# A change to a kernel

A Trainium2 kernel in raw Bass. Each change is traced through the code before it is run; then its result is given, and at the end why.

## The inputs

From the reference program:

~~~python
D_MODEL = 1024
BATCH = 1
SEQ = 1024
DEPTH = 1
DEC_BATCH = 8
DEC_SEQ = 4
PAST_LEN = 8192
PAGE_SIZE = 128
MIX_WIDTH = D_MODEL
POOL_WIDTH = MIX_WIDTH // 2
CONV_WIDTH = MIX_WIDTH - POOL_WIDTH
POOL_WINDOWS = (2, 4, 8, 16)
N_POOL_GROUPS = len(POOL_WINDOWS)
POOL_GROUP = POOL_WIDTH // N_POOL_GROUPS
POOL_STATE = max(POOL_WINDOWS) - 1
CONV_KERNEL = 31
CONV_STATE = CONV_KERNEL - 1
N_IN = POOL_WIDTH + 2 * CONV_WIDTH
PEER_HEADS = 8
PEER_KEY_DIM = 256
PEER_HALF = PEER_KEY_DIM // 2
N_KEYS = 128
N_EXPERTS = N_KEYS * N_KEYS
PEER_TOPK = 16
PEER_BLOCK = 128
N_MOD = 6
EPS = 1e-6
kernel_name = 'hybrid_pool_conformer_peer_adaln_step'
_drawn_inputs = setup_inputs
def setup_inputs(seed: int = 0) -> dict:
    key = jax.random.key(seed)
    ks = jax.random.split(key, 24)
    f32 = jnp.float32
    nrm = lambda k, shp, s: (jax.random.normal(k, shp, f32) * s).astype(f32)
    D = D_MODEL
    return {
        'x_prompt': nrm(ks[0], (BATCH, SEQ, D), 1.0),
        'x_sample': nrm(ks[1], (DEC_BATCH, DEC_SEQ, D), 1.0),
        'state_pool': nrm(ks[2], (DEPTH, DEC_BATCH, POOL_STATE, POOL_WIDTH), 1.0),
        'state_conv': nrm(ks[3], (DEPTH, DEC_BATCH, CONV_STATE, CONV_WIDTH), 0.5),
        'c_prompt': nrm(ks[4], (BATCH, D), 1.0),
        'c_sample': nrm(ks[5], (DEC_BATCH, D), 1.0),
        'w_ada': nrm(ks[6], (DEPTH, D, N_MOD * D), 0.5 * D ** -0.5),
        'b_ada': nrm(ks[7], (DEPTH, N_MOD * D), 0.02),
        'g_norm1': 1.0 + nrm(ks[8], (DEPTH, D), 0.05),
        'g_norm2': 1.0 + nrm(ks[9], (DEPTH, D), 0.05),
        'w_in': nrm(ks[10], (DEPTH, D, N_IN), D ** -0.5),
        'b_in': nrm(ks[11], (DEPTH, N_IN), 0.02),
        'w_pool': nrm(ks[12], (DEPTH, N_POOL_GROUPS, POOL_GROUP, POOL_GROUP), POOL_GROUP ** -0.5),
        'pool_scale': 1.0 + nrm(ks[13], (DEPTH, POOL_WIDTH), 0.1),
        'conv_w': nrm(ks[14], (DEPTH, CONV_KERNEL, 1, CONV_WIDTH), CONV_KERNEL ** -0.5),
        'conv_b': nrm(ks[15], (DEPTH, CONV_WIDTH), 0.02),
        'ln_g': 1.0 + nrm(ks[16], (DEPTH, CONV_WIDTH), 0.05),
        'ln_b': nrm(ks[17], (DEPTH, CONV_WIDTH), 0.02),
        'w_out': nrm(ks[18], (DEPTH, MIX_WIDTH, D), MIX_WIDTH ** -0.5),
        'b_out': nrm(ks[19], (DEPTH, D), 0.02),
        'w_query': nrm(ks[20], (DEPTH, D, PEER_HEADS * PEER_KEY_DIM), D ** -0.5),
        'sub_keys': nrm(ks[21], (DEPTH, PEER_HEADS, 2, N_KEYS, PEER_HALF), PEER_HALF ** -0.5),
        'u_table': nrm(ks[22], (DEPTH, N_EXPERTS, D), D ** -0.5),
        'v_table': nrm(ks[23], (DEPTH, N_EXPERTS, D), PEER_HEADS ** -0.5),
        'g_final': 1.0 + nrm(jax.random.fold_in(key, 99), (D,), 0.05),
    }
def setup_inputs(seed=0):
    import zlib
    import numpy as np
    out = dict(_drawn_inputs(seed))
    spreads = {}
    factors = {'g_norm2': 4.178,
     'b_in': 2.816,
     'pool_scale': 2.735,
     'conv_b': 8.0,
     'ln_g': 6.482,
     'ln_b': 21.447,
     'b_out': 6.887}
    for name, (base, spread) in spreads.items():
        noise = np.random.default_rng([zlib.crc32(name.encode()), seed]).standard_normal(out[name].shape)
        drawn = base * np.exp(spread * noise) if base else spread * noise
        out[name] = __import__('jax').numpy.asarray(drawn.astype(out[name].dtype))
    for name, factor in factors.items():
        out[name] = (out[name] * factor).astype(out[name].dtype)
    return out
~~~

## The kernel

This version passes the check below. Parts that the changes do not touch are left out, as marked.

~~~python
from contextlib import ExitStack
import concourse.bass as bass
from concourse import mybir
F32 = mybir.dt.float32
U32 = mybir.dt.uint32
ALU = mybir.AluOpType
ACT = mybir.ActivationFunctionType
AX = mybir.AxisListType.X
P = 128
D = 1024
KC = D // P
T = 1024
NB = T // P
NS = 8
TS = 4
S = NS * TS
NT = T + S
NR = 1 + NS
G = 4
WIN = [2, 4, 8, 16]
PS = 15
CK = 31
CS = CK - 1
# ... lines 24 to 28 left out
HALF = 512
CH = 4
NCH = P // CH
NSG = S // 4
PARTS = 4
PK = H * K // PARTS
PIECES = 6
NU = 6
NV = 6
RING = 3
LAST = NB - 1
SB = NB
GROUPS = [[0, 1], [2, 3, 4], [5, 6, 7, SB]]
# ... lines 42 to 46 left out
MAXN = MAXP + S
W_IN, W_OUT, W_Q = (2, 1, 0), (0, 1), (0, 1, 2, 3)
HK = KC // 2
def group_tiles(g):
    out = [("in", g, m, h) for m in range(3) for h in range(2)]
    out += [("out", g, n, i, h) for n in range(len(PASSES[g])) for i in range(2) for h in range(2)]
    return out + [("q", g, q, h) for q in range(PARTS) for h in range(2)]
HEAD = [t for t in group_tiles(0) if t[0] == "in"]
TAIL = [t for t in group_tiles(0) if t[0] != "in"]
TILES = [("ada", n, h) for n in range(4) for h in range(2)] + HEAD + [("ada", n, h) for n in range(4, 10) for h in range(2)]
TILES += [t for t in TAIL if t[0] == "out" or t[2] == 0] + [("ada", n, h) for n in (10, 11) for h in range(2)]
TILES += [t for t in TAIL if t[0] == "q" and t[2]]
FIRST = len(TILES)
# ... lines 60 to 66 stand in the diff
Q_NO = {t: i for i, t in enumerate(t for t in TILES if t[0] == "q")}
def rows(b):
    return P if b < NB else S
SCORES = [(part, b) for bs in GROUPS for part in range(PARTS) for b in bs]
# ... lines 71 to 73 left out
TOPS = [(part, b) for b in range(NB + 1) for part in range(PARTS)]
TOP_NO = {x: i for i, x in enumerate(TOPS)}
def query_steps(g):
    out = []
    for part in range(PARTS):
# ... lines 79 to 84 left out
def top_steps(todo):
    out = []
    for i, x in enumerate(todo):
        was = todo[i - 1:i]
        out += [("top", *x, 0)] + [("exp", *w) for w in was] + [("top", *x, 1), ("top", *x, 2)] + [("nrm", *w) for w in was]
        out += [("turn", w[1]) for w in was if w[0] == PARTS - 1] + [("top", *x, i) for i in range(3, PIECES)]
    return out + [("gap", 1), ("exp", *todo[-1]), ("gap", 1), ("nrm", *todo[-1]), ("turn", todo[-1][1])]
def mixer_steps(g):
    bs = GROUPS[g]
    out = [("state",), ("gap", 1)] if SB in bs else []
# ... lines 95 to 97 left out
    out += [("gap", 2)] if SB in bs else []
# ... lines 99 to 102 left out
    for n, bl in enumerate(PASSES[g]):
# ... lines 104 to 110 left out
        if SB in bl:
            out += [("gap", 4), ("norm", SB), ("gap", 2), ("turn2", SB)]
# ... lines 113 to 115 left out
def lay_out():
    slots = [[] for _ in range((NB + 1) * NCH)]
    load = [0] * len(slots)
# ... lines 119 to 123 left out
    def fill(items, at, room):
        last = at
        for i in items:
            if i[0] == "gap":
                at = max(at, last + i[1])
                continue
            while load[at] >= (room if at >= NCH else 8):
                at += 1
            slots[at].append(i)
            load[at] += cost(i)
            last = at
            if i[0] == "s":
                scored[i[1:]] = at
        return at
    def spread(items, s0, s1):
        n = sum(1 for i in items if i[0] == "top")
        at, last = float(s0), s0
        for i in items:
            if i[0] == "gap":
                at = max(at, last + i[1])
                continue
            if i[0] == "top" and i[3] == 0 and i[1:3] in scored:
                at = max(at, scored[i[1:3]] + 4)
            last = int(at)
            slots[last].append(i)
# ... lines 149 to 165 stand in the diff
          u_table, v_table, g_final, y_prompt, y_sample, pool_prompt, conv_prompt, pool_sample, conv_sample):
    x1_dram = nc.dram_tensor("x1_scratch", [NT, D], F32, kind="Internal").ap()
    h2_dram = nc.dram_tensor("h2_scratch", [NB + 1, P, D], F32, kind="Internal").ap()
    s_dram = nc.dram_tensor("score_scratch", [NB + 1, PARTS, P, 4 * NKEY], F32, kind="Internal").ap()
    mod_dram = nc.dram_tensor("mod_scratch", [12, P, P], F32, kind="Internal").ap()
    with ExitStack() as ctx:
        def sb(name, shape, dt=F32):
            return ctx.enter_context(nc.sbuf_tensor(name, shape, dt))
        def sem(name):
            return ctx.enter_context(nc.semaphore(name))
        ps = [ctx.enter_context(nc.psum_tensor(f"bank{i}", [P, HALF], F32)) for i in range(8)]
# ... lines 177 to 193 left out
        gt1 = sb("gt1", [P, D])
        mod2 = sb("mod2", [P, 3, D])
        S2, A2, GT2 = range(3)
        gfin = sb("gfin", [P, D])
        wring = sb("wring", [P, 2, HK, HALF])
# ... lines 199 to 201 left out
        bout = hbuf[0:1, KC * MAXN - D:KC * MAXN]
# ... lines 203 to 218 left out
        xr = sb("xr", [P, 2, D])
        sst = sb("sst", [P, 2, 4])
        nst = sb("nst", [P, 2, 4])
        u_ring = sb("u_ring", [P, NU, D])
        v_ring = sb("v_ring", [P, NV, D])
        h2 = sb("h2", [P, 2, D])
        y = sb("y", [P, D])
        scratch = sb("scratch", [P, D])
# ... lines 227 to 252 left out
        xflat = act_x[:, :, :, :].rearrange("p a j c -> p (a j c)")
        bada = xflat[:, 0:12 * P].rearrange("p (n c) -> p n c", n=12)
        g2q = xflat[:, 12 * P:14 * P].rearrange("p (n c) -> p n c", n=2)
# ... lines 256 to 261 stand in the diff
        diag0 = u_ring[:, :, :].rearrange("p a (b k) -> p (a b) k", k=P)
        csil, prow, cwrow = h2[0:NR, 1, :], h2[0:36, 0, 0:P], h2[0:CK * G, 0, P:2 * P]
        sprow, scrow = xr[0:NS * PS, 1, 0:GW], xr[0:NS * CS // 2, 0, :].rearrange("p (h n) -> p h n", h=2)
        def diag_at(g, c, j):
            d = c * CK + j
            if g == 0:
                d %= 56
                return diag0[:, d] if d < 48 else dring[:, d - 48]
# ... lines 270 to 278 stand in the diff
                last = min(first + 4, (c + 1) * CK) - 1
                if last < DIAGS0:
                    return 0
                return (last - DIAGS0) // CK * NQ + (last - DIAGS0) % CK // 4 + 1
            first = c * CK + q * 4
            last = min(first + 4, (c + 1) * CK) - 1
            if last < 8:
                return batch_no(g, 0, 0)
# ... lines 287 to 299 stand in the diff
        s_in = [sem(f"s_in{i}") for i in range(2)]
        st_stored, y_stored = sem("st_stored"), sem("y_stored")
        const_ready, csil_ready, ct_ps, ct_ready, par_ps, par_ready, key_ps, key_ready, wp_ready = (
            sem(n) for n in ("const_ready", "csil_ready", "ct_ps", "ct_ready", "par_ps", "par_ready", "key_ps", "key_ready", "wp_ready"))
        mod_ps, mod_taken, modt_ps, modt_ready = (sem(n) for n in ("mod_ps", "mod_taken", "modt_ps", "modt_ready"))
        bada_zero, x_zero = sem("bada_zero"), sem("x_zero")
        xss, xstd, xn_ready, xt_ps, xt_taken, xs_ready = (
            sem(n) for n in ("xss", "xstd", "xn_ready", "xt_ps", "xt_taken", "xs_ready"))
        proj_ps, sig_ready, glu_done, hp_ready = (sem(n) for n in ("proj_ps", "sig_ready", "glu_done", "hp_ready"))
        diag_ready, diag_used, conv_taken, box_ready, pool_ps, pool_taken, head_ready = (
            sem(n) for n in ("diag_ready", "diag_used", "conv_taken", "box_ready", "pool_ps", "pool_taken", "head_ready"))
        mean_ps, xc_ready, sq_ready, var_ps, lnstd_ready, yn_ready, cm_ready = (
            sem(n) for n in ("mean_ps", "xc_ready", "sq_ready", "var_ps", "lnstd_ready", "yn_ready", "cm_ready"))
        zs_ps, zs_ready, new_ready, st_ps, st_ready = (sem(n) for n in ("zs_ps", "zs_ready", "new_ready", "st_ps", "st_ready"))
        mix_ps, x1_ready, ss_done, std_done, h2_ready, h2_ps, h2t_ready = (
            sem(n) for n in ("mix_ps", "x1_ready", "ss_done", "std_done", "h2_ready", "h2_ps", "h2t_ready"))
        out_used, q_used, q_ps, qt_ready, s_ps, s_taken, s_used, top_ready, exp_ready, found = (
            sem(n) for n in ("out_used", "q_used", "q_ps", "qt_ready", "s_ps", "s_taken", "s_used", "top_ready", "exp_ready", "found"))
        eidt_ps, eidt_ready, fold_ready = sem("eidt_ps"), sem("eidt_ready"), sem("fold_ready")
        u_free, v_free, gel_ready, act_ready, act_ps, act_taken, x_ready, acc_free, fin_ss, fin_std, y_ready = (
            sem(n) for n in ("u_free", "v_free", "gel_ready", "act_ready", "act_ps", "act_taken", "x_ready", "acc_free", "fin_ss", "fin_std", "y_ready"))
# ... lines 321 to 323 left out
        turned = [sum(1 for s_ in range((p + 1) * NCH) for step in steps[s_] if step[0] == "turn") for p in range(NB + 1)]
        def s_at(part, b):
            return s_sb[:, TOP_NO[part, b] % 2] if b else s0[:, part]
        def norm_tile(b):
            return h2[:, b] if b < 2 else xr_at("x1", b) if b < NB else xr_at("fold", SB)
# ... lines 329 to 331 left out
        def h2_cols(b):
            return h2t[3] if b == SB else h2t[GROUPS[GROUP_OF[b]].index(b)]
# ... lines 334 to 351 left out
        def projected_at(g, m, c):
            return 2 * G * (3 * g + m) + G + c + 1
        XUSE = []
# ... lines 355 to 361 left out
        for s_, todo in enumerate(steps):
            for step in todo:
# ... lines 364 to 374 left out
                elif kind == "norm":
                    transfers[s_ + 2].append(("h2", step[1]))
                    if step[1] == LAST:
                        transfers[s_ + 2].append(("mod2",))
# ... lines 379 to 385 left out
        for s_, todo in enumerate(steps):
            for step in todo:
                if step[0] == "top":
                    part, b, i = step[1:]
                    n = TOP_NO[part, b] + 2
                    if i == 3 and n < len(TOPS) and n >= PARTS + 2:
                        at = max(s_ + 1, spilled[TOPS[n]] + 1)
                        transfers[at].append(("scores", *TOPS[n]))
                        loaded_at[TOPS[n]] = at
                    elif i == 0 and n >= PARTS + 4:
                        assert loaded_at[part, b] < s_, (part, b)
        def tile_source(i):
            t = TILES[i]
            if t[0] == "in":
                w, n = w_in, W_IN[t[2]]
            else:
                w, n = {"ada": w_ada, "out": w_out, "q": w_query}[t[0]], t[-2]
            h = t[-1] * HK * P
            return w[0, h:h + HK * P, n * HALF:(n + 1) * HALF].rearrange("(k p) n -> p k n", p=P)
        def tile_after(*t):
            i = TILE_NO[t]
            return next((j for j in range(i + 1, len(TILES)) if PLACE[j] == PLACE[i]), None)
        V_LAST, U_ALL = LAST * P + CH * (NSG + 2), NB * P + NSG * CH
        def v_place(n):
            if n < V_LAST:
                return v_ring[:, n % NV], v_in[n % NV], n // NV
            k, m = (n - V_LAST) % (NV + NU), (n - V_LAST) // (NV + NU)
# ... lines 413 to 418 stand in the diff
            i = XNO[use]
            eng.wait_ge(xr_in[i % 2], 16 * sum(XDMAS[i % 2:i + 1:2]))
        block = ctx.enter_context(nc.Block())
        @block.sync
        def _(sp):
            def tile(i):
# ... lines 425 to 439 stand in the diff
                    was, a = XUSE[i - 2]
                    if was == "state":
                        sp.wait_ge(zs_ps, 1)
                    elif was == "x":
# ... lines 444 to 450 left out
                if use == "state":
                    if b == 0:
                        sp.dma_start(xr[0:NS * CS // 2, i % 2, :].rearrange("p (h n) -> p h n", h=2),
                                     state_conv[0].rearrange("(h b) s n -> (b s) h n", h=2)).then_inc(xr_in[i % 2], 16)
                    else:
                        sp.dma_start(xr[0:NS * PS, i % 2, 0:GW], state_pool[0].rearrange("b s n -> (b s) n")).then_inc(xr_in[i % 2], 16)
                elif use == "fold":
                    sp.wait_ge(x1_stored[SB % 2], 16 * (SB // 2 + 1))
                    for q in range(4):
                        sp.dma_start(xr[q * S:(q + 1) * S, i % 2], x1_dram[T:NT, :]).then_inc(xr_in[i % 2], 16)
                else:
                    src = x_prompt[0, b * P:(b + 1) * P, :] if b < NB else x_sample.rearrange("b t d -> (b t) d")
                    sp.dma_start(xr[0:rows(b), i % 2], src).then_inc(xr_in[i % 2], 16)
            def bout_load(g):
                sp.wait_ge(proj_ps, projected_at(g, 2, G - 1))
                sp.dma_start(bout, b_out).then_inc(bout_in, 16)
# ... lines 467 to 476 left out
            def h2_load(p):
                sp.wait_ge(h2_stored[p % 2], 16 * (p // 2))
                sp.wait_ge(u_free, P * (p - 1))
                sp.dma_start(h2[:, p % 2], h2_dram[p]).then_inc(h2_in, 16)
# ... lines 481 to 484 left out
            def scores_load(part, b):
                i, n = TOP_NO[part, b], SPILL_NO[part, b]
                sp.wait_ge(s_stored[n % 2], 16 * (n // 2 + 1))
                if i >= PARTS + 2:
                    sp.wait_ge(s_used, i - 1)
                sp.dma_start(s_sb[:, i % 2].rearrange("p a m -> p (a m)"), s_dram[b, part]).then_inc(s_in[i % 2], 16)
            def y_load(b):
                sp.wait_ge(x1_stored[b % 2], 16 * (b // 2 + 1))
                sp.dma_start(y[:, :], x1_dram[b * P:(b + 1) * P, :]).then_inc(y_in, 16)
            def y_store(b):
                sp.wait_ge(y_ready, b + 1)
                sp.dma_start(y_prompt[0, b * P:(b + 1) * P, :], y[:, :]).then_inc(y_stored, 16)
                sp.wait_ge(y_stored, (b + 1) * 16)
# ... lines 498 to 511 stand in the diff
                    sp.dma_start(pool_prompt[0, 0], st_out[0:PS, 0]).then_inc(st_stored, 16)
                elif s == 1:
                    sp.dma_start(conv_prompt[0, 0], st_out[0:CS, 1]).then_inc(st_stored, 16)
                else:
                    for b in range(NS):
                        if s == 2:
                            sp.dma_start(pool_sample[0, b, PS - TS:PS, :], st_out[b * TS:(b + 1) * TS, 2]).then_inc(st_stored, 16)
                        else:
                            sp.dma_start(conv_sample[0, b, CS - TS:CS, :], st_out[b * TS:(b + 1) * TS, 3]).then_inc(st_stored, 16)
# ... lines 521 to 524 left out
            for j in range(4):
                sp.dma_start(bada[j * S:j * S + NR], b_ada[0].rearrange("(n j c) -> j n c", j=4, c=P)[j].unsqueeze(0).broadcast_to([NR, 12, P])
# ... lines 527 to 530 left out
            for row, n_rows, src in ((0, 12, b_in), (12, 4, conv_b), (16, 4, ln_g), (20, 4, ln_b), (24, 4, pool_scale), (28, 8, g_norm1)):
                sp.dma_start(prow[row:row + n_rows, :], src[0].rearrange("(c p) -> c p", p=P)).then_inc(par_in, 16)
            sp.dma_start(cwrow, conv_w[0, :, 0, :].rearrange("j (c p) -> (j c) p", p=P)).then_inc(par_in, 16)
            tile(3)
            xr_load(1)
# ... lines 536 to 543 stand in the diff
                    sp.dma_start(wpn[:, :, :], w_pool[0].rearrange("g c d -> c g d")).then_inc(wp_in, 16)
                elif i == TILE_NO["in", 0, 1, 0]:
# ... lines 546 to 572 stand in the diff
            for part in range(2):
                scores_load(part, 1)
            sp.dma_start(pool_sample[0, :, 0:PS - TS, :], state_pool[0, :, TS:PS, :]).then_inc(st_stored, 16)
            sp.dma_start(conv_sample[0, :, 0:CS - TS, :], state_conv[0, :, TS:CS, :]).then_inc(st_stored, 16)
            for s, todo in enumerate(transfers):
                for t in todo:
                    if t[0] == "xr":
                        xr_load(t[1])
                    elif t[0] == "bout":
                        bout_load(t[1])
# ... lines 583 to 592 left out
                    elif t[0] == "gt1":
                        sample_gt1()
                    elif t[0] == "mod2":
                        sample_mod2()
                p = s // NCH
                if s % NCH == NCH - 2 and 0 < p < NB:
                    h2_load(p + 1)
                if s % NCH == 3 and p >= 2:
                    y_store(p - 2)
                    y_load(p - 1)
            y_store(LAST)
            for j in range(TS):
                sp.dma_start(y[j * S:j * S + NS, :], x1_dram[T:NT, :].rearrange("(r j) d -> j r d", j=TS)[j]).then_inc(y_in, 16)
                sp.dma_start(mod2[j * S:j * S + NS, GT2].rearrange("p (n j c) -> p n j c", n=2, j=4),
                             mod_dram[10:12].rearrange("n (j q) c -> q n j c", q=S)[1:NR]).then_inc(gt2_in, 16)
            sp.wait_ge(y_ready, NB + 1)
            for j in range(TS):
                sp.dma_start(y_sample[:, j, :], y[j * S:j * S + NS, :]).then_inc(y_stored, 16)
            sp.wait_ge(y_stored, NB * 16 + TS * 16)
            sp.wait_ge(st_stored, 16 * (4 + 2 * NS))
        @block.gpsimd
        def _(pool):
# ... lines 615 to 633 left out
                pool.memset(iota[:, k:k + 1], float(k))
            for q in range(4):
                pool.drain()
# ... lines 637 to 642 stand in the diff
                    if b < NB:
                        pool.wait_ge(found, TOP_NO[k // PK, b] + 1)
                    else:
# ... lines 646 to 649 left out
                pool.indirect_dma_start(u_ring[:, n % NU], None, u_table[0], bass.IndirectOffsetOnAxis(ap=col, axis=0)
                                        ).then_inc(u_in[n % NU], 16)
            def v_fetch(b, i):
# ... lines 653 to 655 left out
                if n == 0:
                    pool.wait_ge(q_ps, 2 * PARTS)
# ... lines 658 to 668 left out
            for p in range(NB + 1):
                for c in range(NCH):
# ... lines 671 to 676 left out
                    if p == 0 and c == NCH // 2:
                        pool.wait_ge(mod_taken, 12)
# ... lines 679 to 683 left out
        def _(act):
            act.wait_ge(c_in, 32)
            act.activation(csil, csil, ACT.Silu).then_inc(csil_ready, 1)
            def diagonals(g, c, q):
                n = batch_freed(g, c, q)
                if n:
                    act.wait_ge(diag_used, n)
                for j in range(4 * q, min(4 * q + 4, CK)):
                    last = act.activation(diag_at(g, c, j), ident[:, :], ACT.Copy, scale=cw[:, j, c:c + 1])
                last.then_inc(diag_ready, 1)
            def x_root(b):
                act.wait_ge(xss, b + 1)
                n = rows(b)
                act.activation(sst[0:n, b % 2, 1:2], sst[0:n, b % 2, 0:1], ACT.Sqrt, bias=eps_c[0:n, :], scale=1.0 / D).then_inc(xstd, 1)
# ... lines 698 to 707 left out
            def projected(g, m, c):
                if m == 1:
                    return
                act.wait_ge(proj_ps, projected_at(g, m, c))
# ... lines 712 to 722 left out
            def convolved(g, c):
                act.wait_ge(diag_used, batch_no(g, c, NQ - 1) + 1)
# ... lines 725 to 748 left out
            def h2_root(b):
                act.wait_ge(ss_done, b + 1)
                act.activation(nst[:, b % 2, 1:2], nst[:, b % 2, 0:1], ACT.Sqrt, bias=eps_c[:, :], scale=1.0 / D).then_inc(std_done, 1)
# ... lines 752 to 790 left out
            def spread(b, i):
                act.wait_ge(act_taken, b + 1)
                if b == 0 and i == 0:
                    act.wait_ge(x_zero, 1)
                n = b * P + S * i
                if n >= 2 * S:
                    act.wait_ge(v_free, n - S)
                if b < NB:
                    src = actt[:, :].rearrange("p (j r) -> p j r", j=4)[:, :, 8 * i:8 * i + 8]
                else:
                    src = actt[:, 0:S].rearrange("p (r j) -> p j r", j=TS)
                spots = act_x[:, i % 2, :, XB:XB + 8 * S].rearrange("p j (r c) -> p j r c", c=S)[:, :, :, 0]
                act.activation(spots, src, ACT.Copy).then_inc(x_ready, 1)
            def fin_root(b):
                act.wait_ge(fin_ss, b + 1)
                act.activation(st[:, 3:4], st[:, 2:3], ACT.Sqrt, bias=eps_c[:, :], scale=1.0 / D).then_inc(fin_std, 1)
            def next_tile(*used):
                i = tile_after(*used)
                if i is not None:
                    act.wait_ge(*tile_used(BEFORE[i]))
                    act.dma_start(places[PLACE[i]], tile_source(i)).then_inc(w_at[PLACE[i]], 16)
            def keys(i):
                act.wait_ge(key_ps, i + 1)
                act.activation(keyt[:, 4 * i:4 * i + 4, :], ps[7 - i % 2][:, :].rearrange("p (a m) -> p a m", a=4), ACT.Copy).then_inc(key_ready, 1)
            x_root(0)
# ... lines 816 to 826 stand in the diff
                    projected(0, m, c)
                    if m == 0:
# ... lines 829 to 835 stand in the diff
                    for c, w in enumerate(WIN):
                        act.activation(wpw[:, c, :], wpn[:, c, :], ACT.Copy, scale=1.0 / w)
                    act.drain()
                    act.activation(wpn[:, :, :], wpn[:, :, :], ACT.Copy, scale=-1.0).then_inc(wp_ready, 1)
            for c in range(PE_CONV):
                while made < len(ahead) and batch_freed(0, *ahead[made]) <= batch_no(0, c, NQ - 1) + 1:
                    diagonals(0, *ahead[made])
                    made += 1
# ... lines 844 to 856 left out
            for part in range(PARTS):
# ... lines 858 to 863 left out
            for p in range(NB + 1):
                for c in range(NCH):
                    if p and c == 0:
                        take_weights(p - 1)
                    if p and c in SPREAD_AT:
                        spread(p - 1, SPREAD_AT.index(c))
# ... lines 870 to 926 left out
        def _(dve):
            def modulation(n):
                dve.wait_ge(mod_ps, 2 * n + 2)
                if n >= 2:
                    if n - 2 < 4:
                        dve.wait_ge(modt_ps, n - 1)
                    else:
                        dve.wait_ge(mod_stored[n % 2], 16 * ((n - 6) // 2 + 1))
                m = modst[:, n % 2]
                last = dve.tensor_tensor(m, ps[n % 2][:, 0:P], bada[:, n], ALU.add)
                if n in (8, 9):
                    dve.drain()
                    last = dve.scalar_tensor_tensor(out=m, in0=m, scalar=1.0, in1=g2q[:, n - 8], op0=ALU.add, op1=ALU.mult)
                last.then_inc(mod_taken, 1)
# ... lines 941 to 956 left out
            def sample_columns():
                t0, n = cols(SB)
                dve.wait_ge(xt_taken, SB + 1)
# ... lines 960 to 963 left out
                dve.tensor_tensor(hs, hs, modt[:, 0, :, 1:NR].unsqueeze(3).broadcast_to(shape), ALU.add).then_inc(xs_ready, 1)
# ... lines 965 to 972 left out
            def glu(g, c):
                np, bank = prompt_cols(g), ps[PROJ[c]]
                dve.wait_ge(proj_ps, projected_at(g, 1, c))
# ... lines 976 to 1016 left out
            def centre(g):
# ... lines 1018 to 1020 left out
                dve.tensor_tensor(m, m, ps[4][:, 0:n].unsqueeze(1).broadcast_to([P, G, n]), ALU.subtract).then_inc(xc_ready, 1)
            def scale(g):
# ... lines 1023 to 1026 left out
                m = mixt[:, G:2 * G, 0:n]
                dve.tensor_tensor(m, m, rs[:, 0:n].unsqueeze(1).broadcast_to([P, G, n]), ALU.mult).then_inc(yn_ready, 1)
            def add_x(b):
# ... lines 1030 to 1036 stand in the diff
                dve.drain()
                dve.tensor_tensor(x, x, scratch[0:n, :], ALU.add).then_inc(x1_ready, 1)
                dve.drain()
                if b < NB:
                    dve.tensor_tensor_reduce(scratch[:, :], x, x, 1.0, 0.0, ALU.mult, ALU.add, nst[:, b % 2, 0:1]).then_inc(ss_done, 1)
                    dve.drain()
            def norm(b):
                x, h = xr_at("x1", b) if b < NB else xr_at("fold", SB), norm_tile(b)
# ... lines 1045 to 1051 stand in the diff
                r = nst[:, b % 2, 2:3]
                dve.reciprocal(r, nst[:, b % 2, 1:2])
                dve.drain()
                dve.scalar_tensor_tensor(out=h, in0=x, scalar=r, in1=mod2[:, A2], op0=ALU.mult, op1=ALU.mult)
                dve.drain()
                dve.tensor_tensor(h, h, mod2[:, S2], ALU.add).then_inc(h2_ready, 1)
                dve.drain()
            def top16(vals, idx, src, rep):
                dve.max(vals[:, 0:8], src)
                dve.drain()
                dve.match_replace(rep, vals[:, 0:8], src, -3.0e38)
                dve.max_index(idx[:, 0:8], vals[:, 0:8], src)
# ... lines 1064 to 1070 left out
            def pair_top(j):
                dve.tensor_tensor(comb.rearrange("p (a b) -> p a b", a=K), sv[:, 2 * j].unsqueeze(2).broadcast_to([P, K, K]),
                                  sv[:, 2 * j + 1].unsqueeze(1).broadcast_to([P, K, K]), ALU.add)
                dve.drain()
                top16(fv[:, j], fpos[:, j], comb, comb_rep)
            def key_numbers(a):
                shape = [P, 2, K, K]
                dve.tensor_tensor(hot[:, :, :, :], fhalff[:, :, a * K:(a + 1) * K].unsqueeze(3).broadcast_to(shape),
                                  iota[:, :].unsqueeze(1).unsqueeze(1).broadcast_to(shape), ALU.is_equal)
                dve.drain()
                dve.tensor_tensor(hot[:, :, :, :], hot[:, :, :, :], sif[:, a:4:2, :].unsqueeze(2).broadcast_to(shape), ALU.mult)
# ... lines 1082 to 1084 left out
            def piece(part, b, i):
# ... lines 1086 to 1088 left out
                if i == 0:
                    if b:
                        dve.wait_ge(s_in[n % 2], 16 * ((n - PARTS) // 2 + 1))
# ... lines 1092 to 1138 left out
            def chunk(b, c):
                if c == 0:
                    if b >= 2:
                        dve.wait_ge(h2_in, 16 * (b - 1))
# ... lines 1143 to 1149 left out
            def weigh(b):
                if b < NB:
                    dve.wait_ge(gel_ready, PARTS * (b + 1))
                    dve.tensor_tensor(act_w[:, :], dot[:, b % 2], gate[:, b % RING].rearrange("p h k -> p (h k)"), ALU.mult)
                else:
                    dve.wait_ge(gel_ready, PARTS * NB + 1)
# ... lines 1156 to 1163 left out
            def finish(b):
                dve.wait_ge(v_free, P * (b + 1) if b < NB else P * NB + S)
                dve.wait_ge(gt2_in, 16 if b < NB else 16 * (1 + TS))
                for i in range(2):
                    dve.tensor_tensor(scratch[:, i * HALF:(i + 1) * HALF], acc[i][:, :], mod2[:, GT2, i * HALF:(i + 1) * HALF], ALU.mult)
                dve.drain().then_inc(acc_free, 1)
                dve.wait_ge(y_in, 16 * (b + 1 if b < NB else NB + TS))
# ... lines 1171 to 1176 left out
                dve.scalar_tensor_tensor(out=y[:, :], in0=y[:, :], scalar=st[:, 5:6], in1=gfin[:, :], op0=ALU.mult, op1=ALU.mult).then_inc(y_ready, 1)
# ... lines 1178 to 1181 left out
            modulation(0)
            norm_x(0)
            modulation(1)
# ... lines 1185 to 1189 left out
            modulation(2)
            modulation(3)
# ... lines 1192 to 1194 left out
            dve.scalar_tensor_tensor(out=modt[:, 1], in0=m[:, KC:2 * KC, 0:NR], scalar=1.0, in1=g1t.unsqueeze(2).broadcast_to([P, KC, NR]),
                                     op0=ALU.add, op1=ALU.mult).then_inc(modt_ready, 1)
            for c in range(G):
# ... lines 1198 to 1211 stand in the diff
                add_x(b)
                norm(b)
            for i in range(PIECES):
                piece(0, 0, i)
            modulation(10)
            modulation(11)
            dve.wait_ge(gfin_in, 16)
            for p in range(NB + 1):
                for c in range(NCH):
                    if p < NB or c < NSG:
                        chunk(p, c)
                    slot = p * NCH + c - DVE_LAG
                    for step in steps[slot] if slot >= 0 else []:
# ... lines 1225 to 1232 left out
                        elif kind == "x" and step[1] == SB:
# ... lines 1234 to 1267 left out
        def _(pe):
            def tile(*t):
                i = TILE_NO[t]
                pe.wait_ge(w_at[PLACE[i]], 16 * (NTH[i] + 1))
                return places[PLACE[i]]
            def modulation(n):
                if n >= 2:
                    pe.wait_ge(mod_taken, n - 1)
                bank = ps[n % 2]
                for h in range(2):
                    w = tile("ada", n, h)
                    for k in range(HK):
                        for j in range(4):
                            last = pe.matmul(bank[j * S:(j + 1) * S, 0:P], ct[:, h * HK + k, :], w[:, k, j * P:(j + 1) * P],
                                             start=(h + k == 0), stop=(h * HK + k == KC - 1))
                    last.then_inc(mod_ps, 1)
            def modulation_turned(n):
                pe.wait_ge(mod_taken, n + 1)
                pe.transpose(ps[6][:, n * P:(n + 1) * P], modst[:, n % 2], ident[:, :]).then_inc(modt_ps, 1)
            def keys_turned(i):
                pe.wait_ge(key_in, 16)
                if i >= 2:
                    pe.wait_ge(key_ready, i - 1)
                for a in range(4):
                    last = pe.transpose(ps[7 - i % 2][:, a * P:(a + 1) * P], krow[:, 4 * i + a, :], ident[:, :])
                last.then_inc(key_ps, 1)
# ... lines 1294 to 1304 left out
            def project(g, m, h, c):
# ... lines 1306 to 1320 left out
                last.then_inc(proj_ps, 1)
            def convolve(g, c, q0, q1):
                np = prompt_cols(g)
                if q0 == 0:
                    pe.wait_ge(glu_done, g * G + c + 1)
                    if c == 0:
                        pe.wait_ge(hp_ready, g * G + G)
                    if SB in GROUPS[g]:
                        pe.wait_ge(conv_taken, g * G + c)
                    elif c >= 2:
                        pe.wait_ge(conv_taken, g * G + c - 1)
                for q in range(q0, q1):
                    pe.wait_ge(diag_ready, batch_no(g, c, q) + 1)
                    for j in range(4 * q, min(4 * q + 4, CK)):
                        last = pe.matmul(ps[2 + c % 2][:, 0:np], diag_at(g, c, j), zc[:, c, j:j + np], start=(j == 0), stop=(j == CK - 1))
                        if SB in GROUPS[g]:
                            last = pe.matmul(ps[7][:, c * S:(c + 1) * S], diag_at(g, c, j), zcs[:, c, :, j:j + TS],
                                             start=(j == 0), stop=(j == CK - 1))
                    last.then_inc(diag_used, 1)
            def pool_out(g, c):
# ... lines 1341 to 1344 left out
                if SB in GROUPS[g]:
# ... lines 1346 to 1352 left out
                if SB in GROUPS[g]:
                    box = (box_bs[:, c - 1] if c % 2 else box_as[:, c])[:, :, BX:BX + TS]
                    pe.matmul(ps[7][:, P + c * S:P + (c + 1) * S], wpn[:, c, :], zps[:, c, :, PS:PS + TS], start=True, stop=False)
# ... lines 1356 to 1370 left out
            def mix(b, p, i, h):
                g = GROUP_OF[b]
                w = tile("out", g, p, i, h)
# ... lines 1374 to 1380 stand in the diff
                bank = ps[pair(b)[i]][0:n, :]
                if h == 0:
                    pe.matmul(bank, ones1[0:1, 0:n], bout[:, i * HALF:(i + 1) * HALF], start=True, stop=False)
# ... lines 1384 to 1427 left out
            def numbers(b, p):
                pe.wait_ge(found, TOP_NO[PARTS - 1, b] + 1)
# ... lines 1430 to 1444 left out
            def states_out(s):
# ... lines 1446 to 1451 left out
                for c in range(G):
                    src = (zp[:, c, t:t + PS], zc[:, c, t:t + CS], new_rows[:, 0, c], new_rows[:, 1, c])[s]
# ... lines 1454 to 1456 left out
            def weights(b):
                pe.wait_ge(act_ready, b + 1)
                pe.wait_ge(eidt_ready, turned[min(b, LAST)])
# ... lines 1460 to 1465 left out
            def tokens(b, c):
# ... lines 1467 to 1471 left out
                n_rows = NCH if b < NB else NSG
                a = XB + 31 * r - 8 * i
                for j0 in (0, 2):
# ... lines 1475 to 1478 left out
                    for h in range(2):
                        for j in (j0, j0 + 1):
                            n = b * P + 4 * c + j
                            last = pe.matmul(acc[h][j * S:(j + 1) * S, :], act_x[:, i % 2, j, a:a + S],
                                             v_place(n)[0][:, h * HALF:(h + 1) * HALF], start=(c == 0), stop=(c == n_rows - 1))
# ... lines 1484 to 1491 left out
            modulation(0)
# ... lines 1493 to 1495 left out
            modulation(1)
            modulation(2)
# ... lines 1498 to 1502 left out
            modulation(3)
            modulation_turned(2)
            modulation_turned(3)
            for m in range(3):
# ... lines 1507 to 1524 stand in the diff
            variance(0)
            for b in GROUPS[0]:
                for i in range(2):
                    for h in range(2):
                        mix(b, 0, i, h)
            for part in range(PARTS):
# ... lines 1531 to 1536 left out
                if part == 0:
                    modulation(10)
                    modulation(11)
            for p in range(NB + 1):
                for c in range(NCH):
# ... lines 1542 to 1545 left out
                    for step in steps[p * NCH + c]:
# ... lines 1547 to 1553 left out
                        elif kind == "conv":
                            convolve(step[1], step[2], 2 * step[3], 2 * step[3] + 2)
# ... lines 1556 to 1596 left out
~~~

## The check

Each version is built for the chip and then run in the instruction-level simulator with its race detector on. The run must end, and the outputs must be finite and agree with the reference within bounds. A version can fail by a data race, a semaphore race, a deadlock, NaN or inf, wrong values, a read of memory that it has not written, or a refusal by the build. The simulator fills memory that was never written with NaN and refuses most reads of bytes that still belong to an earlier tile.

## Change 1, to the kernel above

~~~diff
--- before.py
+++ after.py
@@ -60,7 +60,7 @@
 for g_ in range(1, NG):
     TILES += group_tiles(g_)
 TILE_NO = {t: i for i, t in enumerate(TILES)}
-PLACE = [i % 4 if i < FIRST else (i - FIRST) % 2 for i in range(len(TILES))]
+PLACE = [i if i < 8 else i % 4 if i < FIRST else (i - FIRST) % 2 for i in range(len(TILES))]
 NTH = [sum(1 for j in range(i) if PLACE[j] == PLACE[i]) for i in range(len(TILES))]
 BEFORE = [max([j for j in range(i) if PLACE[j] == PLACE[i]], default=None) for i in range(len(TILES))]
 OUT_NO = {t: i for i, t in enumerate(t for t in TILES if t[0] == "out")}
@@ -149,17 +149,17 @@
             if i[0] == "top":
                 at += max(s1 - at, 1) / n
                 n -= 1
-    at = 2
+    at = 5
     for g in range(1, NG):
         steps = mixer_steps(g) + [("gap", 1)] + query_steps(g)
         if SB in GROUPS[g]:
             steps += [("state_out", s) for s in range(4)]
         at = fill(steps, at, ROOM[g])
-    first = [("exp", 0, 0), ("nrm", 0, 0)] + top_steps([(part, 0) for part in range(1, PARTS)] + [(part, 1) for part in range(PARTS)])
-    spread(first, 0, NCH)
-    for b in range(2, NB):
-        spread(top_steps([(part, b) for part in range(PARTS)]), (b - 1) * NCH + 8, b * NCH + 5)
-    spread(top_steps([(part, SB) for part in range(PARTS)]), LAST * NCH + 6, NB * NCH - 3)
+    spread(top_steps([(part, 0) for part in range(1, PARTS)]), 0, 18)
+    slots[5] += [("exp", 0, 0), ("nrm", 0, 0)]
+    for b in range(1, NB):
+        spread(top_steps([(part, b) for part in range(PARTS)]), 18 + 30 * (b - 1), 18 + 30 * b)
+    spread(top_steps([(part, SB) for part in range(PARTS)]), 18 + 30 * LAST, NB * NCH - 3)
     return slots
 def build(nc, x_prompt, x_sample, state_pool, state_conv, c_prompt, c_sample, w_ada, b_ada, g_norm1, g_norm2,
           w_in, b_in, w_pool, pool_scale, conv_w, conv_b, ln_g, ln_b, w_out, b_out, w_query, sub_keys,
@@ -256,6 +256,7 @@
         more = [v_ring[:, 2 * i:2 * i + 2, :].rearrange("p a (b n) -> p (a b) n", n=HALF) for i in range(2)]
         ct = y[:, 0:KC * S].rearrange("p (k r) -> p k r", k=KC)
         modst = y[:, KC * S:KC * S + 2 * P].rearrange("p (n c) -> p n c", n=2)
+        more += [r[:, a:a + 2, :].rearrange("p a (b n) -> p (a b) n", n=HALF) for r, a in ((u_ring, 0), (u_ring, 2), (u_ring, 4), (v_ring, 4))]
         places = [wring[:, 0], wring[:, 1]] + more
         krow = v_ring[:, 4:6, :].rearrange("p a (b k) -> p (a b) k", k=P)
         s0 = v_ring[:, 4:6, :].rearrange("p a (b c k) -> p (a b) c k", b=2, k=P)
@@ -270,9 +271,9 @@
             return dring[:, d % 8]
         NQ = 8
         DIAGS0 = 56
-        PE_CONV = 2
+        PE_CONV = 1
         def batch_no(g, c, q):
-            return (g * G + c - (PE_CONV if g else 0)) * NQ + q
+            return (g * G + c - (G - PE_CONV if g else 0)) * NQ + q
         def batch_freed(g, c, q):
             if g == 0:
                 first = c * CK + q * 4
@@ -287,13 +288,15 @@
             return batch_no(g, (last - 8) // CK, (last - 8) % CK // 4) + 1
         c_in, par_in, wp_in, key_in, bada_in, g2_in, gfin_in = (
             sem(n) for n in ("c_in", "par_in", "wp_in", "key_in", "bada_in", "g2_in", "gfin_in"))
-        w_at = [sem(f"w_at{i}") for i in range(4)]
+        w_at = [sem(f"w_at{i}") for i in range(8)]
         xr_in = [sem(f"xr_in{i}") for i in range(2)]
-        bout_in, gt1_in, mod2_in, gt2_in, h2_in, y_in = (
-            sem(n) for n in ("bout_in", "gt1_in", "mod2_in", "gt2_in", "h2_in", "y_in"))
+        bout0_in, gt1_in, mod2_in = (sem(n) for n in ("bout0_in", "gt1_in", "mod2_in"))
+        bout_in, gt1s_in, mod2s_in, gt2_in, h2_in, y_in = (
+            sem(n) for n in ("bout_in", "gt1s_in", "mod2s_in", "gt2_in", "h2_in", "y_in"))
         u_in = [sem(f"u_in{i}") for i in range(NU)]
         v_in = [sem(f"v_in{i}") for i in range(NV)]
         mod_stored = [sem(f"mod_stored{i}") for i in range(2)]
+        mod_last = sem("mod_last")
         x1_stored = [sem(f"x1_stored{i}") for i in range(2)]
         h2_stored = [sem(f"h2_stored{i}") for i in range(2)]
         s_stored = [sem(f"s_stored{i}") for i in range(2)]
@@ -413,6 +416,9 @@
             if k < NV:
                 return v_ring[:, k], v_in[k], V_LAST // NV + m
             return u_ring[:, k - NV], u_in[k - NV], U_ALL // NU + m
+        def mod_row(eng, out, n, r, count, ready):
+            src = mod_dram[2 * n:2 * n + 2].rearrange("n (j q) c -> q n j c", q=S)[r]
+            eng.dma_start(out.rearrange("p (n j c) -> p n j c", n=2, j=4), src.unsqueeze(0).broadcast_to([count, 2, 4, P])).then_inc(ready, 16)
         def xr_at(*use):
             return xr[:, XNO[use] % 2]
         def xr_wait(eng, *use):
@@ -425,15 +431,6 @@
                 if BEFORE[i] is not None:
                     sp.wait_ge(*tile_used(BEFORE[i]))
                 sp.dma_start(places[PLACE[i]], tile_source(i)).then_inc(w_at[PLACE[i]], 16)
-            def mod_store(n):
-                sp.wait_ge(mod_taken, n + 1)
-                sp.dma_start(mod_dram[n], modst[:, n % 2]).then_inc(mod_stored[n % 2], 16)
-            def mod_row(out, n, r, count, ready):
-                src = mod_dram[2 * n:2 * n + 2].rearrange("n (j q) c -> q n j c", q=S)[r]
-                sp.dma_start(out.rearrange("p (n j c) -> p n j c", n=2, j=4), src.unsqueeze(0).broadcast_to([count, 2, 4, P])).then_inc(ready, 16)
-            def mod_wait(n):
-                for i in range(2):
-                    sp.wait_ge(mod_stored[i], 16 * (n - 1))
             def xr_load(i):
                 use, b = XUSE[i]
                 if i >= 2:
@@ -498,14 +495,14 @@
             def sample_gt1():
                 sp.wait_ge(x1_ready, NB)
                 for r in range(NS):
-                    mod_row(gt1[r * TS:(r + 1) * TS, :], 2, 1 + r, TS, gt1_in)
+                    mod_row(sp, gt1[r * TS:(r + 1) * TS, :], 2, 1 + r, TS, gt1s_in)
             def sample_mod2():
                 sp.wait_ge(h2_ready, NB)
                 for q in range(4):
                     for r in range(NS):
                         p0 = q * S + r * TS
                         for a, n in ((S2, 3), (A2, 4)):
-                            mod_row(mod2[p0:p0 + TS, a], n, 1 + r, TS, mod2_in)
+                            mod_row(sp, mod2[p0:p0 + TS, a], n, 1 + r, TS, mod2s_in)
             def state_store(s):
                 sp.wait_ge(st_ready, s + 1)
                 if s == 0:
@@ -536,8 +533,6 @@
             for i in range(4, FIRST + 2):
                 tile(i)
                 was = TILES[i - 4]
-                if was[0] == "ada" and was[1] >= 4 and was[2]:
-                    mod_store(was[1])
                 if was[0] == "q" and was[3]:
                     spill(was[2], 1)
                 if i == TILE_NO["in", 0, 0, 0]:
@@ -546,27 +541,22 @@
                     for j in range(4):
                         sp.dma_start(g2q[j * S:j * S + NR], g_norm2[0].rearrange("(i j c) -> j i c", i=2, j=4)[j].unsqueeze(0).broadcast_to([NR, 2, P])
                                      ).then_inc(g2_in, 16)
+                    sp.wait_ge(mod_ps, 8)
                     sp.dma_start(krow, sub_keys[0].rearrange("h p m k -> m (h p) k")).then_inc(key_in, 16)
-                elif i == TILE_NO["ada", 9, 1]:
-                    mod_wait(2)
-                    mod_row(gt1[:, :], 2, 0, P, gt1_in)
-                elif i == TILE_NO["out", 0, 0, 1, 1]:
-                    bout_load(0)
-                    mod_wait(3)
-                    mod_row(mod2[:, S2], 3, 0, P, mod2_in)
-                elif i == TILE_NO["q", 0, 0, 1]:
-                    mod_wait(4)
-                    mod_row(mod2[:, A2], 4, 0, P, mod2_in)
-                    sp.dma_start(gfin[:, :], g_final.rearrange("(a d) -> a d", a=1).broadcast_to([P, D])).then_inc(gfin_in, 16)
                 elif i == TILE_NO["out", 0, 0, 0, 1]:
                     xr_load(2)
                     xr_load(3)
+                elif i == TILE_NO["q", 0, 0, 1]:
+                    sp.dma_start(gfin[:, :], g_final.rearrange("(a d) -> a d", a=1).broadcast_to([P, D])).then_inc(gfin_in, 16)
                 elif i == TILE_NO["q", 0, 2, 1]:
+                    for n in (10, 11):
+                        sp.wait_ge(mod_taken, n + 1)
+                        sp.dma_start(mod_dram[n], modst[:, n % 2]).then_inc(mod_last, 16)
                     x1_store(0)
                     x1_store(1)
             spill(PARTS - 1, 1)
-            mod_wait(5)
-            mod_row(mod2[:, GT2], 5, 0, P, gt2_in)
+            sp.wait_ge(mod_last, 16 * 2)
+            mod_row(sp, mod2[:, GT2], 5, 0, P, gt2_in)
             xr_load(4)
             xr_load(5)
             y_load(0)
@@ -637,6 +627,16 @@
                 pool.affine_select(out=sel[:, :], in_=sel[:, :], compare_op=ALU.not_equal, fill=1.0, base=-q * S,
                                    pattern=[[-1, S]], channel_multiplier=1)
             pool.drain().then_inc(const_ready, 1)
+            pool.wait_ge(proj_ps, projected_at(0, 2, G - 1))
+            pool.dma_start(bout, b_out).then_inc(bout0_in, 16)
+            for n in range(4, 10):
+                pool.wait_ge(mod_taken, n + 1)
+                pool.dma_start(mod_dram[n], modst[:, n % 2]).then_inc(mod_stored[n % 2], 16)
+                if n % 2:
+                    for i in range(2):
+                        pool.wait_ge(mod_stored[i], 16 * (n // 2 - 1))
+                    out, ready = {5: (gt1[:, :], gt1_in), 7: (mod2[:, S2], mod2_in), 9: (mod2[:, A2], mod2_in)}[n]
+                    mod_row(pool, out, n // 2, 0, P, ready)
             def u_fetch(b, k):
                 n = b * P + k
                 if k % PK == 0:
@@ -816,11 +816,11 @@
             x_root(1)
             act.wait_ge(par_ready, 1)
             ahead = [(c, q) for c in range(PE_CONV) for q in range(NQ)]
-            for c, q in ahead[:2]:
-                diagonals(0, c, q)
             act.wait_ge(modt_ready, 1)
             for b in GROUPS[0]:
                 x_columns(b)
+            for c, q in ahead[:2]:
+                diagonals(0, c, q)
             made = 2
             for m in (0, 2):
                 for c in range(G):
@@ -829,7 +829,7 @@
                         diagonals(0, *ahead[made])
                         made += 1
                 if m == 0:
-                    while batch_freed(0, *ahead[made]) == 0:
+                    while made < len(ahead) and batch_freed(0, *ahead[made]) == 0:
                         diagonals(0, *ahead[made])
                         made += 1
                     act.wait_ge(wp_in, 16)
@@ -1030,7 +1030,10 @@
                 n = rows(b)
                 x = xr_at("x1", b)[0:n]
                 dve.wait_ge(mix_ps, b + 1)
-                dve.wait_ge(gt1_in, 16 if b < NB else 16 * (1 + NS))
+                if b < NB:
+                    dve.wait_ge(gt1_in, 16)
+                else:
+                    dve.wait_ge(gt1s_in, 16 * NS)
                 xr_wait(dve, "x1", b)
                 for h in range(2):
                     dve.tensor_tensor(scratch[0:n, h * HALF:(h + 1) * HALF], ps[pair(b)[h]][0:n, :], gt1[0:n, h * HALF:(h + 1) * HALF], ALU.mult)
@@ -1045,7 +1048,10 @@
                 if b == SB:
                     xr_wait(dve, "fold", SB)
                     dve.tensor_tensor_reduce(scratch[:, :], x, x, 1.0, 0.0, ALU.mult, ALU.add, nst[:, b % 2, 0:1]).then_inc(ss_done, 1)
-                dve.wait_ge(mod2_in, 16 * (2 if b < NB else 2 + 4 * NS * 2))
+                if b < NB:
+                    dve.wait_ge(mod2_in, 16 * 2)
+                else:
+                    dve.wait_ge(mod2s_in, 16 * 4 * NS * 2)
                 if 2 <= b < NB:
                     dve.wait_ge(x1_stored[b % 2], 16 * (b // 2 + 1))
                 dve.wait_ge(std_done, b + 1)
@@ -1198,14 +1204,10 @@
                 glu(0, c)
             dve.drain()
             taps(PE_CONV, G)
-            modulation(4)
-            modulation(5)
             boxes(0)
-            modulation(6)
-            modulation(7)
             dve.wait_ge(g2_in, 16 * 4)
-            modulation(8)
-            modulation(9)
+            for n in range(4, 10):
+                modulation(n)
             centre(0)
             scale(0)
             for b in GROUPS[0]:
@@ -1374,7 +1376,10 @@
                 t0, n = cols(b)
                 first = i == 0 and h == 0
                 if first and b == GROUPS[g][0]:
-                    pe.wait_ge(bout_in, 16 * (g + 1))
+                    if g:
+                        pe.wait_ge(bout_in, 16 * g)
+                    else:
+                        pe.wait_ge(bout0_in, 16)
                     pe.wait_ge(cm_ready, g + 1)
                 if first and p:
                     pe.wait_ge(h2t_ready, b - 1)
@@ -1507,18 +1512,14 @@
                 for h in range(2):
                     for c in range(G):
                         project(0, m, h, c)
-            convolve(0, 0, 0, NQ)
-            modulation(4)
-            modulation(5)
-            convolve(0, 1, 0, NQ)
-            modulation(6)
-            modulation(7)
+            for c in range(PE_CONV):
+                convolve(0, c, 0, NQ)
+            keys_turned(0)
+            keys_turned(1)
+            for n in range(4, 10):
+                modulation(n)
             for c in range(G):
                 pool_out(0, c)
-            modulation(8)
-            modulation(9)
-            keys_turned(0)
-            keys_turned(1)
             mean(0)
             keys_turned(2)
             keys_turned(3)
~~~

### Trace

1. Hunks in order.
 - `PLACE` gives tiles 0..7 eight places.
 - Slot lists: mixer fill starts at 5. Tops are spread over 0..18, then 30 slots per block; `exp`/`nrm` of (0,0) go to slot 5.
 - `places` gains u_ring 0:2, 2:4, 4:6 and v_ring 4:6.
 - `PE_CONV` is 1, and `batch_no` changes.
 - Semaphores: `w_at` has eight; `bout0_in`, `gt1s_in`, `mod2s_in`, `mod_last` are new.
 - `mod_row` takes an engine. Modulation stores 4..9, three rows and the first bout load move from SP to Pool.
 - SP: `krow` waits `mod_ps` 8; stores 10 and 11 use `mod_last`.
 - ACT: diagonals go after `x_columns`; one loop gains a bound.
 - DVE: waits split, and modulations 4..9 follow `boxes`.
 - PE: `mix` waits on `bout0_in` or `bout_in`; one convolution, then keys 0 and 1, modulations 4..9, then `pool_out`.

2. Tile numbering. ada 0..3 is 0..7, in is 8..13, ada 4..9 is 14..25. Assuming one pass in group 0, out is 26..29, q0 is 30..31, ada 10..11 is 32..35, q1..3 is 36..41, and FIRST is 42. Tiles 4..7 have `BEFORE` None, so they load without a wait into fresh bytes. Tile 8 has place 0 and `BEFORE` 0; tile 12 has `BEFORE` 8. `NTH` is recomputed from `PLACE`, so `16 * (NTH[i] + 1)` is 16 for tiles 4..7 and 32 for tile 8. Tile 42 still follows 40. Each new view is [P, 4, 512], which is HK by HALF, so the DMA shapes match.

3. Does anything overwrite places 4..7 too soon? `diag0` covers u_ring, and ACT writes it. The first `diagonals` now stands after `act.wait_ge(modt_ready, 1)`. DVE raises that after modulation(3), which waits `mod_ps` 8, when PE has finished tiles 0..7. For place 7, `krow` is the same v_ring 4:6; `sp.wait_ge(mod_ps, 8)` precedes its load. PE reaches that count without needing krow or tile 10, so no loop of waits forms. Both overlaps are ordered.

4. Diagonals: `ahead` has 8 entries. Two are made first, then one per c for m == 0, reaching 6; the `while made < len(ahead)` makes 7 and 8 and stops at its bound. The largest d is 30, under 48, so group 0 stays out of `dring`. `batch_no(0,0,7)` is 7; `batch_no(1,0,0)` is (4 - 3) * 8 = 8. PE increments `diag_used` 8 times in group 0, so producer and consumer counts agree.

5. Pool stream. It waits `proj_ps` 24 (8*2+4+4), the last projection of group 0, then loads `bout` into hbuf's tail. For n = 4..9 it waits `mod_taken` n+1 and stores. Before each row, n=5 waits both `mod_stored` at 16, n=7 at 32, n=9 at 48: each is the full total of its stores. DVE modulation(6) waits `mod_stored[0]` 16 (store 4), modulation(8) 32, modulation(10) 48, modulation(11) `mod_stored[1]` 48. Could Pool block its own fetches for ever? Modulations 4..9 need taps, boxes and g2q, none of which needs a u fetch, so it gets through.

6. `mod_last`: SP stores 10 and 11 at i = 39, after ada tiles 32..35 are issued. The wait is 32, the sum of both. `y_load(0)` later overwrites `modst` and `ct` in y. Stores 4..9 have ended because DVE modulations 10 and 11 waited 48 on each `mod_stored`, and SP has `mod_taken` 12. The removed `mod_wait(5)` is thereby covered.

7. Row semaphores. `gt1_in` gets one DMA, wait 16. `mod2_in` gets two, wait 32. `gt1s_in` gets 8, wait 128. `mod2s_in` gets 4*8*2 = 64, wait 1024. SP reads `mod_dram` for samples after `x1_ready` NB or `h2_ready` NB, which follow DVE's waits on the rows that Pool loaded after its stores. `bout_in` now starts at group 1, so `16 * g` is exact.

8. PE order. `keys_turned(0)` and `(1)` write banks 7 and 6 after `convolve(0,0)`, which waits `glu_done` 1 and `hp_ready` 4. Is a projection still being read there? `PROJ` and the waits of `project` are left out; the pool projection is last (W_IN ends in 0), and its four copies are done by `hp_ready` 4. Against `pool_out`: the earlier order put keys right behind `pool_out` without a `pool_taken` wait in `keys_turned`, so sharing 6 or 7 would already have been a conflict; its bank line is left out. Modulation(6) waits `mod_taken` 5, which DVE reaches after taps and boxes without PE's `pool_out`. No cycle appears.

9. Schedule. `spread` of (1..3, 0) has 18 tops over 18 slots, one per slot: (1,0) at 0..5, (2,0) at 6..11, (3,0) at 12..17, then `exp` at 18, `nrm` and `turn` at 19. Chunks read those parts' experts from chunks 8, 16 and 24, so `found` arrives in time for a small DVE lag. For b=1, 24 tops are 1.25 slots apart from 18; part 0 ends near 25, before chunk 32. For SB, 228..253, `exp` is at 253, `nrm` and `turn` at 254, under 256, so `turned[LAST]` counts it.

10. Does slot 5 break (0,0)? `top_steps` always puts `nrm` of the former part before piece 3 of the next. Here (1,0,3), (1,0,4), (1,0,5) stand at slots 3, 4, 5 ahead of `exp(0,0)` and `nrm(0,0)`. If `exp` reads `fv`, `pair_top` of (1,0) overwrites it first; if piece 5 already put the values into `gate`, nothing is lost. The bodies of piece 5, `exp` and `nrm` are left out. `found` cannot lie in `nrm`: chunk 0 comes before any slot's steps on DVE and needs the first `found`. Hence `nrm` is only the gate's normalisation, and `gate` is kept per block and part. Printed lines show no conflict; the exposure stays open.

11. Order of counts: `exp(0,0)` at slot 5 is before `exp(1,0)` at 7, and `nrm(0,0)` before `nrm(1,0)` at 9, so counts keep TOP order. For score loads, (0,1,3) near 21 triggers (2,1), whose piece 0 is at 33, which satisfies the assert. Later blocks depend on `scored`, whose costs are left out; `scored + 4` pushes tops behind the spill.

12. Weighing. No printed line shows a fault. The riskiest new access is ACT's diagonals over the weight tiles in u_ring, closed by `act.wait_ge(modt_ready, 1)`. The remaining doubt is slot 5 with `fv`. The forecast is that the version should pass, with that doubt kept.

Verdict before the run: it passes the check (chance of passing: 64 in 100).

### Result

The version passed the check. It also gave the right result on a Trainium2 chip.

## Why change 1 passed

A near version deadlocked:

~~~text
DeadlockException: Deadlock detected!
simulate(): machine quiescent with 49 timeline(s) still parked — deadlock:
  core 0 I-10894: parked on SemWait { wait: SyncWait { sync_type: semaphore, id: 177, ant_name: Some("diag_used"), wait_mode: sem_ge_imm, wait_value: Some(24), wait_reg: None }, receive_overhead_ns: 11 }
  core 0 I-17790: parked on SemWait { wait: SyncWait { sync_type: semaphore, id: 168, ant_name: Some("xn_ready"), wait_mode: sem_ge_imm, wait_value: Some(3), wait_reg: None }, receive_overhead_ns: 29 }
~~~

From that version to this one:

~~~diff
--- before.py
+++ after.py
@@ -274,5 +274,5 @@
         PE_CONV = 1
         def batch_no(g, c, q):
-            return (g * G + c - (PE_CONV if g else 0)) * NQ + q
+            return (g * G + c - (G - PE_CONV if g else 0)) * NQ + q
         def batch_freed(g, c, q):
             if g == 0:
~~~

Diagonal batches are counted by one running number across the convolutions, so that number must match how often PE has incremented `diag_used`. With `PE_CONV = 1`, PE convolves one channel chunk of group 0, which gives NQ = 8 increments. Group 1 must therefore begin at batch 8. The line `return (g * G + c - (G - PE_CONV if g else 0)) * NQ + q` gives (4 + 0 - 3) * 8 = 8.

The near version keeps `PE_CONV if g else 0` and gives (4 - 1) * 8 = 24. For group 1's first batches `batch_freed` returns `batch_no(g, 0, 0)`, and before ACT comes to those, DVE's `halo` executes `dve.wait_ge(diag_used, batch_no(g, 0, 0))` with 24. Only 8 increments exist by then, and the next ones need diagonals that ACT has not made. The message shows exactly `diag_used` with `wait_value: Some(24)`; the `xn_ready` wait for 3 is likely a consequence of the stall. At the old value 2, G - PE_CONV and `PE_CONV` are both 2, so the old formula agreed by coincidence.

The deciding rule, that a wait must not exceed the increments that can come before it, follows from the code, and the near run's message confirms it. This version ran through in the simulator and gave the right result on a chip.

The trace in hindsight. The forecast was right. Step 4 decided it: `batch_no(1,0,0)` is (4 - 3) * 8 = 8, equal to the increments of group 0.

One step has a false statement. Step 8 says "the earlier order put keys right behind `pool_out`"; before the change `modulation(8)` and `modulation(9)` stood between them.

Steps 8, 10 and 11 rested partly on left-out lines: the banks of `pool_out` and the projections, the bodies of `exp` and `nrm`, and the spill times behind the assert. The pass shows that none of these fails on the simulated schedule, including the slot 5 doubt about `fv`.

To carry over. When a change alters how many chunks one engine handles in the first group, recompute the first running batch number of the next group and compare it with the increments really made. A formula that holds at the old constant may do so only because, as here, G - `PE_CONV` equalled `PE_CONV`.
